# A change to a kernel

A Trainium2 kernel in raw Bass. Each change is traced through the code before it is run; then its result is given, and at the end why.

## The inputs

From the reference program:

~~~python
D_MODEL = 1024
BATCH = 1
SEQ = 512
DEPTH = 2
CHUNK = 64
LEFT_CHUNKS = 8
BAND_CHUNKS = LEFT_CHUNKS + 1
BAND_LEN = BAND_CHUNKS * CHUNK
HEAD_DIM = 64
MIX_A_WIDTH = D_MODEL // 2
MIX_B_WIDTH = D_MODEL - MIX_A_WIDTH
A_HEADS = MIX_A_WIDTH // HEAD_DIM
MAX_REL = 2 * CHUNK
SSM_GROUP = 16
SSM_GROUPS = MIX_B_WIDTH // SSM_GROUP
SSM_STATE = 64
DT_MIN = 1e-3
DT_MAX = 1e-1
C_WIDTH = D_MODEL
C_HEADS = C_WIDTH // HEAD_DIM
SB_BLOCK = 128
D_FF = -(-8 * D_MODEL // (3 * 256)) * 256
DEEPNORM_ALPHA = (2 * DEPTH) ** 0.25
DEEPNORM_BETA = (8 * DEPTH) ** -0.25
LN_EPS = 1e-5
N_EVEN = (DEPTH + 1) // 2
N_ODD = DEPTH // 2
EVEN_IN = 3 * MIX_A_WIDTH + MIX_B_WIDTH
ODD_IN = 3 * C_WIDTH
kernel_name = "hybrid_chunkattn_s5_stickbreak_deepnorm"
~~~

The reference program's inputs, by name, type and shape:

~~~text
x: float32 [1, 512, 1024]
even_w_in: float32 [1, 1024, 2048]
even_rel_bias: float32 [1, 8, 257]
ssm_lambda_re: float32 [1, 32, 64]
ssm_lambda_im: float32 [1, 32, 64]
ssm_b_re: float32 [1, 32, 64, 16]
ssm_b_im: float32 [1, 32, 64, 16]
ssm_c_re: float32 [1, 32, 16, 64]
ssm_c_im: float32 [1, 32, 16, 64]
ssm_d: float32 [1, 32, 16]
ssm_log_dt: float32 [1, 32]
ssm_glu_w: float32 [1, 512, 512]
ssm_glu_b: float32 [1, 512]
even_w_out: float32 [1, 1024, 1024]
odd_w_in: float32 [1, 1024, 3072]
odd_w_out: float32 [1, 1024, 1024]
ffn_w1: float32 [2, 1024, 2816]
ffn_w3: float32 [2, 1024, 2816]
ffn_w2: float32 [2, 2816, 1024]
ln_mix_g: float32 [2, 1024]
ln_mix_b: float32 [2, 1024]
ln_ffn_g: float32 [2, 1024]
ln_ffn_b: float32 [2, 1024]
~~~

## The kernel

This version passes the check below. Parts that the changes do not touch are left out, as marked.

~~~python
import math
from contextlib import ExitStack
import numpy as np
import concourse.bass as bass
from concourse import mybir
P = 128
D = 1024
S = 512
KT = D // P
NT = S // P
DFF = 2816
FT = DFF // P
WA = 512
AT = WA // P
HD = 64
A_HEADS = WA // HD
C_HEADS = D // HD
CHUNK = 64
MAX_REL = 2 * CHUNK
NREL = 2 * MAX_REL + 1
G, GI, PS = 32, 16, 64
PAIRS = G // 2
GQ = G // AT
PQ = PAIRS // AT
L = P // GI
NC = S // L
ALPHA = 4.0 ** 0.25
EPS = 1e-5
QSCALE = HD ** -0.5
MASKED = -1e30
WB = 1024
RAW = 3
WS = 5
TAIL = 4
ALU = mybir.AluOpType
ACT = mybir.ActivationFunctionType
F32 = mybir.dt.float32
F32R = mybir.dt.float32r
AX = mybir.AxisListType
# ... lines 40 to 42 left out
ROUNDER = 1.5 * 2.0 ** 23
PI_BELOW = 3.1415925
TRI = {0: 0, 1: 512, 3: 896, 2: 1024}
TRI_W = 1280
def build(nc, x, even_w_in, rel, lam_re, lam_im, b_re, b_im, c_re, c_im, d_skip, log_dt, glu_w, glu_b,
          even_w_out, odd_w_in, odd_w_out, w1, w3, w2, ln_mix_g, ln_mix_b, ln_ffn_g, ln_ffn_b, out):
    blocks = []
    def feature_tile(w, c0):
        blocks.append(w[:, c0:c0 + P].rearrange("(k p) n -> p k n", p=P))
    def row_tiles(w, r0, c0, cols):
        n = WB // cols
        blocks.append(w[r0:r0 + n * P, c0:c0 + cols].rearrange("(k p) n -> p k n", p=P))
# ... lines 55 to 63 left out
    GLU = len(blocks)
    for b in range(2):
        blocks.append(glu_w[0][:, b * 256:(b + 1) * 256].rearrange("(k p) n -> p k n", p=P))
    EOUT = len(blocks)
    for k in range(KT):
        row_tiles(ewo, k * P, 0, D)
    FFN = [len(blocks), 0]
    def ffn_blocks(layer):
        FFN[layer] = len(blocks)
        for m in range(FT):
            feature_tile(w1[layer], m * P)
            feature_tile(w3[layer], m * P)
        for k in range(FT):
            row_tiles(w2[layer], k * P, 0, D)
    ffn_blocks(0)
    OV = len(blocks)
    for k in range(KT):
        row_tiles(owi, k * P, 2 * D, D)
    OQK = len(blocks)
# ... lines 83 to 85 left out
    OOUT = len(blocks)
# ... lines 87 to 89 left out
    NBLK = len(blocks)
    ctx = ExitStack()
    with ctx:
        base = 16512
        fence = ctx.enter_context(nc.sbuf_tensor("fence", [P, (229344 - base) // 4], F32))
        at = [base]
        def put(name, shape, dt=F32, off=None):
            o = at[0] if off is None else off
            t = nc.alloc_sbuf_tensor_at(name, shape, dt, offset=o)
            size = (4 * int(np.prod(shape[1:])) + 31) // 32 * 32
            if off is None:
                at[0] += size
            return t, o + size
        def fixed(name, shape, dt=F32):
            return put(name, shape, dt)[0]
        raw = fixed("raw", [P, RAW, WB])
        whi = fixed("whi", [P, WS, WB], F32R)
        wlo = fixed("wlo", [P, WS, WB], F32R)
        xhi = fixed("xhi", [P, KT, S], F32R)
        xlo = fixed("xlo", [P, KT, S], F32R)
# ... lines 110 to 112 left out
        ghi = fixed("ghi", [P, FT, S], F32R)
        glo = fixed("glo", [P, FT, S], F32R)
        lnp = fixed("lnp", [P, 2, D])
        arena_end = at[0]
        ident = fixed("ident", [P, P])
# ... lines 118 to 122 left out
        mv = fixed("mv", [P, NT, 2])
        lns = fixed("lns", [P, NT, 4])
# ... lines 125 to 128 left out
        def even(name, shape, dt=F32):
            t, e[0] = put(name, shape, dt, e[0])
            assert e[0] <= arena_end, (name, e[0] - arena_end)
            return t
        pt = even("pt", [P, NT, S])
        bias = even("bias", [P, 2, S])
# ... lines 135 to 190 left out
        ps = ctx.enter_context(nc.psum_tensor("ps", [P, 8, S], F32))
        psf = ps[:].rearrange("p b n -> p (b n)")
        u_dram = nc.dram_tensor("u_scratch", (AT, P, S), F32, kind="Internal").ap()
        y_dram = nc.dram_tensor("y_scratch", (AT, P, S), F32, kind="Internal").ap()
        rel_dram = nc.dram_tensor("rel_scratch", (A_HEADS, 5 * P), F32, kind="Internal").ap()
        def sem(name):
            return ctx.enter_context(nc.semaphore(name))
        w_landed = [sem(f"w_landed{i}") for i in range(RAW)]
        w_hi, w_lo, w_used = sem("w_hi"), sem("w_lo"), sem("w_used")
# ... lines 200 to 203 left out
        turned, x_hi, x_ready = sem("turned"), sem("x_hi"), sem("x_ready")
# ... lines 205 to 220 left out
        s_done, s_biased, s_negmax, s_exp, p_ready, pt_done, pt_out, pv_done, ao_hi, ao_out = (
            sem(n) for n in ("s_done", "s_biased", "s_negmax", "s_exp", "p_ready", "pt_done", "pt_out",
                             "pv_done", "ao_hi", "ao_out"))
        ao_kept = sem("ao_kept")
        y_gelu, y_hi, y_ready, glu_done, glu_sig, ob_ready, ob_hi, mix_b = (
            sem(n) for n in ("y_gelu", "y_hi", "y_ready", "glu_done", "glu_sig", "ob_ready", "ob_hi", "mix_b"))
        acc_done, var_ready, std_ready, scale_ready, normed, h_ready, lnp_landed, h_landed = (
            sem(n) for n in ("acc_done", "var_ready", "std_ready", "scale_ready", "normed", "h_ready",
                             "lnp_landed", "h_landed"))
        silu_ready, g_ready, g_hi, g_lo = (sem(n) for n in ("silu_ready", "g_ready", "g_hi", "g_lo"))
        ov_out, oqk_out = sem("ov_out"), sem("oqk_out")
        z_done, l_ready, z_read, sp_raw, sp_masked, sp_hi, sp_lo, r_done, lw_ready, w_exp, w_ready, opv_done, o_out = (
            sem(n) for n in ("z_done", "l_ready", "z_read", "sp_raw", "sp_masked", "sp_hi", "sp_lo", "r_done", "lw_ready",
                             "w_exp", "w_ready", "opv_done", "o_out"))
# ... lines 235 to 237 left out
        ITEMS = [(hd, i) for hd in range(A_HEADS) for i in range(NT)]
        TICKS = len(ITEMS) + NT - 1
        STEPS = 7
        SSM_BANK = (7, 5)
        def ssm_steps(n):
            after = [(n // STEPS - 1, 5), (n // STEPS - 1, 6)] if n % STEPS == 0 else []
            now = [(n // STEPS, n % STEPS)] if n % STEPS < 5 else []
            return [(q, st) for q, st in after + now if 0 <= q < AT]
        def ssm_read(q, st):
            k = STEPS * q + st
            return ssm_out[k % 2], k // 2 + 1
        X_USED = 24
        def qk_of(n):
            return n // 4 + 2 if n % 4 == 3 and n // 4 + 2 < 2 * AT else None
        block = ctx.enter_context(nc.Block())
        @block.sync
        def _(sp_):
            eng = nc.sync
            issued = [0]
            def weights_upto(n):
                while issued[0] < min(n, NBLK):
                    b = issued[0]
                    if b >= RAW:
                        sp_.wait_ge(w_lo, b - RAW + 1)
                    src = blocks[b]
                    dst = raw[:, b % RAW, :].rearrange("p (k n) -> p k n", k=src.shape[1])
                    eng.dma_start(dst, src).then_inc(w_landed[b % RAW], 16)
                    issued[0] += 1
# ... lines 266 to 296 left out
            def load_bias(hd):
                if hd >= 2:
                    sp_.wait_ge(s_biased, NT * (hd - 1))
                src = bass.AP(rel_dram.tensor, hd * 5 * P, [[1, P], [1, S]])
                eng.dma_start(bias[:, hd % 2, :], src).then_inc(bias_landed[hd % 2], 16)
            def ssm_moves(steps):
                for q, s in steps:
# ... lines 304 to 313 left out
                    if s == 6:
                        sp_.wait_ge(*ssm_read(q, 5))
                        sp_.wait_ge(*ssm_read(q, 6))
                        eng.dma_start(y_dram[q], y8[:].rearrange("p g c -> p (g c)")).then_inc(y_stored, 16)
                        sp_.wait_ge(y_stored, 16 * (q + 1))
                        src = y_dram[q].rearrange("(t j) (g c) -> g j t c", t=L, g=GQ)
                        for g in range(GQ):
                            eng.dma_start(yT[GI * g:GI * (g + 1), q], src[g]).then_inc(y_landed[q], 16)
            sp_.wait_ge(rel_stored, 16)
            sp_.wait_ge(x_ready, NT)
            load_bias(0)
            load_bias(1)
# ... lines 326 to 332 left out
            def load_norm(n):
                for i, p in enumerate([(ln_mix_g, ln_mix_b), (ln_ffn_g, ln_ffn_b)][n % 2]):
                    eng.dma_start(lnp[:, i, :], p[n // 2].partition_broadcast(P)).then_inc(lnp_landed, 16)
            weights_upto(GLU + WS + RAW)
            sp_.wait_ge(pv_done, A_HEADS)
            sp_.wait_ge(s_biased, A_HEADS * NT)
            sp_.wait_ge(ssm_done, STEPS * AT)
            sp_.wait_ge(xs_ready, 2 * AT)
            sp_.wait_ge(toep_landed, 16 * L * AT)
            for t in range(NT):
                eng.dma_start(h[:, t, :], xt[t]).then_inc(h_landed, 16)
            load_norm(0)
            weights_upto(FFN[0] + 3)
            for n, upto in ((1, OV + 3), (2, FFN[1] + 3), (3, NBLK)):
                sp_.wait_ge(h_ready, NT * n)
                load_norm(n)
                weights_upto(upto)
            ot = out[0].rearrange("(t p) d -> t p d", p=P)
            for t in range(NT):
                sp_.wait_ge(h_ready, 3 * NT + t + 1)
                eng.dma_start(ot[t], h[:, t, :]).then_inc(out_stored, 16)
            sp_.wait_ge(out_stored, 16 * NT)
        @block.gpsimd
        def _(pool):
            eng = nc.gpsimd
            eng.memset(ident[:], 0.0).then_inc(const_zero, 1)
            eng.memset(ones[:].bitcast(F32), 1.0).then_inc(const_ready, 1)
            eng.memset(toep[:], 0.0).then_inc(const_ready, 1)
            eng.memset(xsr[:, :, 0:1], 0.0).then_inc(const_ready, 1)
            eng.memset(xsi[:, :, 0:1], 0.0).then_inc(const_ready, 1)
            pool.wait_ge(const_zero, 1)
            eng.affine_select(out=ident[:], in_=ident[:], compare_op=ALU.not_equal, fill=1.0, base=0,
                              pattern=[[-1, P]], channel_multiplier=1).then_inc(const_ready, 1)
            pool.wait_ge(const_ready, 5)
            eng.affine_select(out=tri[:], in_=ones[:].bitcast(F32), compare_op=ALU.is_gt, fill=0.0, base=0,
                              pattern=[[-1, P]], channel_multiplier=1).then_inc(const_ready, 1)
            split = [0]
            def lower_upto(n):
                while split[0] < min(n, NBLK):
                    b = split[0]
                    pool.wait_ge(w_hi, b + 1)
                    eng.tensor_tensor(wlo[:, b % WS, :], raw[:, b % RAW, :], whi[:, b % WS, :].bitcast(F32),
                                      ALU.subtract).then_inc(w_lo, 1)
                    split[0] += 1
            def mask(t, signal):
                for j in range(NT):
                    o = TRI[j]
                    eng.affine_select(out=t[:, o:o + P], in_=t[:, o:o + P], compare_op=ALU.is_gt, fill=0.0,
                                      base=0, pattern=[[1, P]], channel_multiplier=-1).then_inc(signal, 1)
            own = [0]
            def link(ins):
                own[0] += 1
                ins.then_inc(pool_self, 1)
                pool.wait_ge(pool_self, own[0])
            def sum_of_products(o_, a, b, c, d, op, signal, value):
                n = int(np.prod(o_.shape[1:]))
                t0, t1 = (gt[:, k, 0:n].rearrange("p (a b c) -> p a b c", b=o_.shape[2], c=GI) for k in range(2))
                eng.tensor_tensor(t0, a, b, ALU.mult).then_inc(pool_self, 1)
                own[0] += 1
                link(eng.tensor_tensor(t1, c, d, ALU.mult))
                eng.tensor_tensor(o_, t0, t1, op).then_inc(signal, 1)
                pool.wait_ge(signal, value)
            def build_in(q):
                if q:
                    pool.wait_ge(ssm_done, STEPS * (q - 1) + 2)
                pq = slice(q * PQ, (q + 1) * PQ)
                sh = (P, PQ, L, GI)
                b_r = bbr[:, pq].unsqueeze(2).broadcast_to(sh)
                b_i = bbi[:, pq].unsqueeze(2).broadcast_to(sh)
                a_r, a_i = (pw[:, k, pq, 0:L].unsqueeze(3).broadcast_to(sh) for k in range(2))
                sum_of_products(wnr[:], b_r, a_r, b_i, a_i, ALU.subtract, wn_ready, 2 * q + 1)
                sum_of_products(wni[:], b_r, a_i, b_i, a_r, ALU.add, wn_ready, 2 * q + 2)
            def build_out(q):
                if q:
                    pool.wait_ge(ssm_done, STEPS * q)
                pq = slice(q * PQ, (q + 1) * PQ)
                for half in range(2):
                    lo = half * (L // 2)
                    n = L // 2 + half
                    sh = (P, PQ, n, GI)
                    c_r = cr[:, pq].unsqueeze(2).broadcast_to(sh)
                    c_i = nci[:, pq].unsqueeze(2).broadcast_to(sh)
                    a_r, a_i, a_n = (pw[:, k, pq, lo:lo + n].unsqueeze(3).broadcast_to(sh) for k in range(3))
                    sum_of_products(cxr[:, :, lo:lo + n], c_r, a_r, c_i, a_i, ALU.add, cx_ready,
                                    4 * q + 2 * half + 1)
                    sum_of_products(cxi[:, :, lo:lo + n], c_r, a_n, c_i, a_r, ALU.add, cx_ready,
                                    4 * q + 2 * half + 2)
            lower_upto(2 * AT + 2)
            pool.wait_ge(tables_ready, 1)
            build_in(0)
            lower_upto(2 * AT + 3)
# ... lines 424 to 426 left out
                if n % STEPS == 2 and n // STEPS + 1 < AT:
                    build_in(n // STEPS + 1)
                if n and n % STEPS == 0 and n // STEPS < AT:
                    build_out(n // STEPS)
                if qk_of(n) is not None:
                    lower_upto(2 * AT + qk_of(n) + 5)
            lower_upto(OQK + WS)
            for hd in range(C_HEADS + 1):
                lower_upto(OQK + min(hd, C_HEADS - 1) + WS)
                if hd < C_HEADS:
                    pool.wait_ge(sp_raw, hd + 1)
                    mask(sp, sp_masked)
                if hd:
                    pool.wait_ge(w_exp, hd)
                    mask(wt[:, (hd - 1) % 3], w_ready)
            lower_upto(NBLK)
        @block.scalar
        def _(act):
            eng = nc.scalar
            rounded = [0]
            own = [0]
            def upper_upto(n):
                while rounded[0] <= min(n, NBLK - 1):
                    b = rounded[0]
                    act.wait_ge(w_landed[b % RAW], 16 * (b // RAW + 1))
                    if b >= WS:
                        act.wait_ge(w_used, b - WS + 1)
                    eng.copy(whi[:, b % WS, :], raw[:, b % RAW, :]).then_inc(w_hi, 1)
                    rounded[0] += 1
            def link(ins):
                own[0] += 1
                ins.then_inc(act_self, 1)
                act.wait_ge(act_self, own[0])
            def upper_x(n, t):
                act.wait_ge(turned, NT * n + t + 1)
                eng.copy(xhi[:, :, t * P:(t + 1) * P],
                         psf[:, 2 * t * S:2 * (t + 1) * S].rearrange("p (k n) -> p k n", k=KT)).then_inc(x_hi, 1)
            act.wait_ge(lam_landed, 48)
            eng.activation(dt2[:], dt2[:], ACT.Exp).then_inc(dt_ready, 1)
# ... lines 466 to 510 left out
            def qk_out(n):
                if n % 2 == 0:
                    project_out(AT + n, qT[:, n // 2, :].rearrange("p (t n) -> p t n", n=P)[:, :, ::-1], QSCALE)
                else:
                    project_out(AT + n, kT[:, n // 2, :])
# ... lines 516 to 521 left out
            def softmax_exp(n):
                w = (ITEMS[n][1] + 1) * P
                act.wait_ge(s_negmax, n + 1)
                eng.activation(sc[:, n % 3, 0:w], sc[:, n % 3, 0:w], ACT.Exp, bias=sm[:, n % 3, 1:2],
                               accum_out=sm[:, n % 3, 2:3]).then_inc(s_exp, 1)
            def turned_out(n):
                hd, i = ITEMS[n]
                act.wait_ge(pt_done, n + 1)
                if hd and i == 0:
                    act.wait_ge(pv_done, hd)
                eng.copy(pt[:, 0:i + 1, i * P:(i + 1) * P],
                         ps[:, 2 + n % 2, 0:(i + 1) * P].rearrange("p (j n) -> p j n", n=P)[:, :, ::-1]).then_inc(
                             pt_out, 1)
            def pair_keep(j):
                act.wait_ge(pv_done, 2 * j + 2)
                eng.copy(kept[:, j, :], ps[:, 6, :]).then_inc(ao_kept, 1)
            def pair_upper(j):
                if j < 2:
                    act.wait_ge(ao_kept, j + 1)
                else:
                    act.wait_ge(pv_done, 2 * j + 2)
                act.wait_ge(w_used, GLU)
                eng.copy(xhi[:, j, :], kept[:, j, :] if j < 2 else ps[:, 6, :]).then_inc(ao_hi, 1)
# ... lines 545 to 569 left out
            for m in range(AT):
                if m % 2:
                    act.wait_ge(w_used, GLU + m // 2 + 1)
                else:
                    act.wait_ge(glu_done, m // 2 + 1)
                if m >= 2:
                    act.wait_ge(ob_ready, m - 1)
                eng.activation(sg[:, m % 2, :], ps[:, 4 + m % 2, :], ACT.Sigmoid,
                               bias=glub[:, m:m + 1]).then_inc(glu_sig, 1)
                act.wait_ge(ob_ready, m + 1)
                eng.copy(xhi[:, AT + m, :].rearrange("p (c t) -> p c t", t=L),
                         gt[:, m % 2, :].rearrange("p (t c) -> p c t", t=L)).then_inc(ob_hi, 1)
            def norm(n, first):
                for t in range(NT + 1):
                    if t < NT:
                        act.wait_ge(var_ready, NT * n + t + 1)
                        eng.activation(lns[:, t, 1:2], lns[:, t, 0:1], ACT.Sqrt).then_inc(std_ready, 1)
                        act.wait_ge(scale_ready, NT * n + t + 1)
                        eng.activation(h[:, t, :], h[:, t, :], ACT.Identity, bias=lns[:, t, 3:4],
                                       scale=lns[:, t, 2:3]).then_inc(normed, 1)
                    if t and n < 3:
                        upper_x(n + 1, t - 1)
            def product(first, nk):
                for k in range(nk):
                    upper_upto(first + k)
            def ffn(layer):
                f = FFN[layer]
                for m in range(FT):
                    upper_upto(f + 2 * m + 4)
                    c = layer * FT + m
                    act.wait_ge(w_used, f + 2 * m + 1)
                    if m >= 2:
                        act.wait_ge(g_ready, c - 1)
                    eng.activation(sg[:, m % 2, :], ps[:, 2 * (m % 2), :], ACT.Silu).then_inc(silu_ready, 1)
                    upper_upto(f + 2 * m + 5)
                    act.wait_ge(g_ready, c + 1)
                    eng.copy(ghi[:, m, :], gt[:, m % 2, :]).then_inc(g_hi, 1)
                product(f + 2 * FT, FT)
            product(EOUT, KT)
# ... lines 609 to 614 left out
            upper_upto(OQK + 3)
            act.wait_ge(w_used, OV + KT)
            for t in range(NT):
                eng.copy(ov[:, t, :], psf[:, 2 * t * S:2 * (t + 1) * S]).then_inc(ov_out, 1)
            def stick_logs(hd):
                act.wait_ge(z_done, hd + 1)
                if hd:
                    act.wait_ge(z_read, hd)
                link(eng.activation(lg[:], psf[:, 0:TRI_W], ACT.Abs))
                link(eng.activation(lg[:], lg[:], ACT.Exp, scale=-1.0))
                eng.activation(lg[:], lg[:], ACT.Ln, bias=1.0).then_inc(l_ready, 1)
            def stick_upper(hd):
                act.wait_ge(sp_masked, NT * (hd + 1))
                if hd:
                    act.wait_ge(r_done, hd)
                eng.copy(sphi[:], sp[:]).then_inc(sp_hi, 1)
            def stick_exp(hd):
                act.wait_ge(lw_ready, hd + 1)
                eng.activation(wt[:, hd % 3], wt[:, hd % 3], ACT.Exp).then_inc(w_exp, 1)
            def oqk_outs(n):
                upper_upto(OQK + n + 4)
                act.wait_ge(w_used, OQK + n + 1)
                if n % 2 == 0:
                    eng.mul(oq[:, n // 2, :], ps[:, 6, :], QSCALE).then_inc(oqk_out, 1)
                else:
                    eng.copy(ok[:, n // 2, :], ps[:, 6, :]).then_inc(oqk_out, 1)
            def pair_out(j):
                act.wait_ge(opv_done, 2 * j + 2)
                eng.copy(oq[:, j, :], ps[:, 7, :]).then_inc(o_out, 1)
            def mix_upper(j):
                act.wait_ge(o_out, j + 1)
                eng.copy(xhi[:, j, :], oq[:, j, :]).then_inc(omix_hi, 1)
            for n in range(2):
                oqk_outs(n)
            stick_logs(0)
            for hd in range(C_HEADS):
                if hd + 2 < C_HEADS:
                    oqk_outs(hd + 2)
                stick_upper(hd)
# ... lines 654 to 669 left out
        def _(dve):
            eng = nc.vector
            own = [0]
            def count(ins):
                own[0] += 1
                ins.then_inc(dve_self, 1)
            def settle():
                dve.wait_ge(dve_self, own[0])
            def link(ins):
                count(ins)
                settle()
            def tt(o_, a, b, op):
                return eng.tensor_tensor(o_, a, b, op)
            def lower_x(n, t):
                dve.wait_ge(x_hi, NT * n + t + 1)
                cols = slice(t * P, (t + 1) * P)
                tt(xlo[:, :, cols], psf[:, 2 * t * S:2 * (t + 1) * S].rearrange("p (k n) -> p k n", k=KT),
                   xhi[:, :, cols].bitcast(F32), ALU.subtract).then_inc(x_ready, 1)
            def products4(a_r, a_i, b_r, b_i, n, shape):
                v4 = [t[:, 0:n] if len(shape) == 1 else
                      t[:, 0:n].rearrange("p (a b) -> p a b", b=shape[-1]) if len(shape) == 2 else
                      t[:, 0:n].rearrange("p (a b c) -> p a b c", b=shape[-2], c=shape[-1]) for t in t4]
                for o_, (a, b) in zip(v4, ((a_r, b_r), (a_i, b_i), (a_r, b_i), (a_i, b_r))):
                    count(tt(o_, a, b, ALU.mult))
                settle()
                return v4
            def cmul(o_r, o_i, a_r, a_i, b_r, b_i, n, shape):
                v4 = products4(a_r, a_i, b_r, b_i, n, shape)
                count(tt(o_r, v4[0], v4[1], ALU.subtract))
                count(tt(o_i, v4[2], v4[3], ALU.add))
                settle()
# ... lines 701 to 704 left out
            def q_(i):
                return pl[:, i, :]
            def q2(i):
                return pl[:, i, :].rearrange("a (b p) -> a b p", b=2)
# ... lines 709 to 767 left out
            def wide(i, n):
                return par[:, i, :].unsqueeze(2).broadcast_to((P, PAIRS, n))
# ... lines 770 to 811 left out
                def flat(t):
                    return t[:].rearrange("p a c -> p (a c)")
# ... lines 814 to 862 left out
            def normalised(n):
                w = (ITEMS[n][1] + 1) * P
                dve.wait_ge(s_exp, n + 1)
                link(eng.reciprocal(sm[:, n % 3, 3:4], sm[:, n % 3, 2:3]))
                eng.tensor_scalar(sc[:, n % 3, 0:w], sc[:, n % 3, 0:w], sm[:, n % 3, 3:4], None,
                                  ALU.mult).then_inc(p_ready, 1)
            def pair_lower(j):
                dve.wait_ge(ao_hi, j + 1)
                tt(xlo[:, j, :], kept[:, j, :] if j < 2 else ps[:, 6, :], xhi[:, j, :].bitcast(F32), ALU.subtract).then_inc(ao_out, 1)
# ... lines 872 to 880 left out
            for q in range(AT):
                dve.wait_ge(y_hi, q + 1)
                tt(ylo[:, q, :], yT[:, q].rearrange("p t c -> p (t c)"), yhi[:, q, :].bitcast(F32),
                   ALU.subtract).then_inc(y_ready, 1)
            for m in range(AT):
                dve.wait_ge(glu_sig, m + 1)
# ... lines 887 to 889 left out
                tt(xlo[:, AT + m, :].rearrange("p (c t) -> p c t", t=L),
                   gt[:, m % 2, :].rearrange("p (t c) -> p c t", t=L),
                   xhi[:, AT + m, :].rearrange("p (c t) -> p c t", t=L).bitcast(F32), ALU.subtract).then_inc(mix_b, 1)
            def norm(n):
                dve.wait_ge(lnp_landed, 32 * (n + 1))
                def statistics(t):
                    if t < NT - 1:
                        dve.wait_ge(acc_done, (NT - 1) * n + t + 1)
                    else:
                        dve.wait_ge(w_used, (EOUT + KT, FFN[0] + 3 * FT, OOUT + KT, FFN[1] + 3 * FT)[n])
                    link(eng.scalar_tensor_tensor(out=h[:, t, :], in0=h[:, t, :], scalar=ALPHA,
                                                  in1=psf[:, 2 * t * S:2 * (t + 1) * S], op0=ALU.mult, op1=ALU.add))
                    for c in range(2):
                        count(eng.bn_stats(stats[:, t, c, :], h[:, t, c * S:(c + 1) * S]))
                    settle()
                    link(eng.bn_aggr(mv[:, t, :], stats[:, t].rearrange("p a b -> p (a b)")))
                    eng.tensor_scalar(lns[:, t, 0:1], mv[:, t, 1:2], EPS, None, ALU.add).then_inc(var_ready, 1)
                def scales(t):
                    dve.wait_ge(std_ready, NT * n + t + 1)
                    link(eng.reciprocal(lns[:, t, 2:3], lns[:, t, 1:2]))
                    eng.tensor_scalar(lns[:, t, 3:4], mv[:, t, 0:1], -1.0, lns[:, t, 2:3],
                                      ALU.mult, ALU.mult).then_inc(scale_ready, 1)
                def gain(t):
                    dve.wait_ge(normed, NT * n + t + 1)
                    link(tt(h[:, t, :], h[:, t, :], lnp[:, 0, :], ALU.mult))
                    tt(h[:, t, :], h[:, t, :], lnp[:, 1, :], ALU.add).then_inc(h_ready, 1)
                for t in range(NT + 1):
                    if t < NT:
                        statistics(t)
                        scales(t)
                    if t:
                        gain(t - 1)
                    if n < 3 and t >= 2:
                        lower_x(n + 1, t - 2)
                if n < 3:
                    lower_x(n + 1, NT - 1)
            def ffn(layer):
                for m in range(FT):
                    c = layer * FT + m
                    dve.wait_ge(silu_ready, c + 1)
                    dve.wait_ge(w_used, FFN[layer] + 2 * m + 2)
                    if m >= 2:
                        dve.wait_ge(g_lo, c - 1)
                    tt(gt[:, m % 2, :], ps[:, 2 * (m % 2) + 1, :], sg[:, m % 2, :], ALU.mult).then_inc(g_ready, 1)
                    dve.wait_ge(g_hi, c + 1)
                    tt(glo[:, m, :], gt[:, m % 2, :], ghi[:, m, :].bitcast(F32), ALU.subtract).then_inc(g_lo, 1)
            dve.wait_ge(h_landed, 16 * NT)
            norm(0)
            ffn(0)
            norm(1)
            def stick_plus(hd):
                dve.wait_ge(l_ready, hd + 1)
                if hd:
                    dve.wait_ge(sp_lo, hd)
                eng.scalar_tensor_tensor(out=sp[:], in0=psf[:, 0:TRI_W], scalar=0.0, in1=lg[:], op0=ALU.max,
                                         op1=ALU.add).then_inc(sp_raw, 1)
                if hd >= 3:
                    dve.wait_ge(opv_done, hd - 2)
                eng.scalar_tensor_tensor(out=wt[:, hd % 3], in0=psf[:, 0:TRI_W], scalar=0.0, in1=lg[:],
                                         op0=ALU.min, op1=ALU.subtract).then_inc(z_read, 1)
            def stick_lower(hd):
                dve.wait_ge(sp_hi, hd + 1)
                tt(splo[:], sp[:], sphi[:].bitcast(F32), ALU.subtract).then_inc(sp_lo, 1)
            def stick_weight(hd):
                dve.wait_ge(r_done, hd + 1)
                dve.wait_ge(z_read, hd + 1)
                tt(wt[:, hd % 3], wt[:, hd % 3], psf[:, 3 * S:3 * S + TRI_W], ALU.subtract).then_inc(lw_ready, 1)
# ... lines 957 to 969 left out
        def _(pe):
            eng = nc.tensor
            def three(o_, w_hi_, w_lo_, x_hi_, x_lo_, start, stop):
                eng.matmul(o_, w_hi_, x_hi_, start=start, stop=False)
                eng.matmul(o_, w_hi_, x_lo_, start=False, stop=False)
                return eng.matmul(o_, w_lo_, x_hi_, start=False, stop=stop)
            def feature_major(b, o_, hi, lo, nk=KT, col=0, cols=P):
                pe.wait_ge(w_lo, b + 1)
                wh = whi[:, b % WS, :].rearrange("p (k n) -> p k n", k=nk)
                wl = wlo[:, b % WS, :].rearrange("p (k n) -> p k n", k=nk)
                c = slice(col, col + P)
                for k in range(nk):
                    mm = three(o_, wh[:, k, c], wl[:, k, c], hi[:, k, :], lo[:, k, :], k == 0, k == nk - 1)
                return mm
            def token_rows(b, k, r, width, hi, lo, t, bank, n_half, start, stop):
                c = slice(t * P, (t + 1) * P)
                for half in range(n_half):
                    w = slice(r * width + half * S, r * width + half * S + S)
                    o_ = ps[:, bank + half, :]
                    eng.matmul(o_, hi[:, k, c], whi[:, b % WS, w], start=start, stop=False)
                    eng.matmul(o_, hi[:, k, c], wlo[:, b % WS, w], start=False, stop=False)
                    mm = eng.matmul(o_, lo[:, k, c], whi[:, b % WS, w], start=False, stop=stop)
                return mm
            def token_major(first, nk, hi, lo, ready=None, order=(0, 1, 2, 3), before=None):
                for k in range(nk - TAIL):
                    pe.wait_ge(w_lo, first + k + 1)
                    if ready:
                        ready(k)
                    for t in order:
                        if k == 0 and before:
                            before(t)
                        mm = token_rows(first + k, k, 0, D, hi, lo, t, 2 * t, 2, k == 0, False)
                    mm.then_inc(w_used, 1)
                for t in range(NT):
                    for k in range(nk - TAIL, nk):
                        if t == 0:
                            pe.wait_ge(w_lo, first + k + 1)
                            if ready:
                                ready(k)
                        mm = token_rows(first + k, k, 0, D, hi, lo, t, 2 * t, 2, False, k == nk - 1)
                        if t == NT - 1 and k < nk - 1:
                            mm.then_inc(w_used, 1)
                    if t < NT - 1:
                        mm.then_inc(acc_done, 1)
                mm.then_inc(w_used, 1)
                return mm
            def turn(n, t):
                for k in range(KT):
                    mm = eng.transpose(psf[:, 2 * t * S + k * P:2 * t * S + (k + 1) * P],
                                       h[:, t, k * P:(k + 1) * P], ident[:])
                mm.then_inc(turned, 1)
            pe.wait_ge(const_ready, 5)
            for t in range(NT):
                pe.wait_ge(x_landed[t], 16)
                turn(0, t)
            pe.wait_ge(x_ready, NT)
            def project(n, b):
                if n >= 2:
                    pe.wait_ge(proj_out, n - 1)
                mm = feature_major(b, ps[:, 4 + n % 2, :], xhi, xlo)
                mm.then_inc(w_used, 1)
            project(0, 0)
            pe.wait_ge(pl_ready, 1)
# ... lines 1033 to 1052 left out
            def qk_part(n, part):
                b = 2 * AT + n
                if part == 0:
                    pe.wait_ge(proj_out, 3 if n == 0 else AT + n if n > 1 else 1)
                    pe.wait_ge(w_lo, b + 1)
                for k in (2 * part, 2 * part + 1):
                    c = slice(k * P, (k + 1) * P)
                    mm = three(ps[:, 6 if n == 1 else 4, :], whi[:, b % WS, c], wlo[:, b % WS, c], xhi[:, k, :],
                               xlo[:, k, :], k == 0, k == KT - 1)
                if part == 3:
                    mm.then_inc(w_used, 1)
# ... lines 1064 to 1113 left out
            def scores(n):
                hd, i = ITEMS[n]
                rows = slice((hd % 2) * HD, (hd % 2 + 1) * HD)
                if i == 0 and hd % 2 == 0:
                    pe.wait_ge(proj_out, AT + hd + 2)
                if n >= 2:
                    pe.wait_ge(s_biased, n - 1)
                eng.matmul(ps[:, n % 2, 0:(i + 1) * P], qT[rows, hd // 2, i * P:(i + 1) * P],
                           kT[rows, hd // 2, 0:(i + 1) * P], start=True, stop=True).then_inc(s_done, 1)
            def turn_probs(n):
                hd, i = ITEMS[n]
                pe.wait_ge(p_ready, n + 1)
                if n >= 2:
                    pe.wait_ge(pt_out, n - 1)
                for j in range(i + 1):
                    mm = eng.transpose(ps[:, 2 + n % 2, j * P:(j + 1) * P], sc[:, n % 3, j * P:(j + 1) * P], ident[:])
                mm.then_inc(pt_done, 1)
            def head_out(hd):
                rows = slice((hd % 2) * HD, (hd % 2 + 1) * HD)
                pe.wait_ge(pt_out, NT * (hd + 1))
                if hd in (2, 4):
                    pe.wait_ge(ao_kept, hd // 2)
                if hd == 6:
                    pe.wait_ge(ao_out, hd // 2)
                for j in range(NT):
                    mm = eng.matmul(ps[rows, 6, j * P:S], v[:, j, hd * HD:(hd + 1) * HD], pt[:, j, j * P:S],
                                    start=(j == 0), stop=(j == NT - 1))
                mm.then_inc(pv_done, 1)
# ... lines 1142 to 1152 left out
            for m in range(AT):
# ... lines 1154 to 1156 left out
                mm = feature_major(b, ps[:, 4 + m % 2, :], yhi, ylo, nk=AT, col=(m % 2) * P)
                mm.then_inc(w_used if m % 2 else glu_done, 1)
            pe.wait_ge(ao_out, A_HEADS // 2)
            def mix_ready(k):
                if k >= AT:
                    pe.wait_ge(mix_b, k - AT + 1)
            def glu_banks_read(t):
                if t == 2:
                    pe.wait_ge(glu_sig, AT)
            token_major(EOUT, KT, xhi, xlo, mix_ready, (0, 1, 3, 2), glu_banks_read)
            def turns(n):
                for t in range(NT):
                    pe.wait_ge(h_ready, NT * (n - 1) + t + 1)
                    turn(n, t)
                pe.wait_ge(x_ready, NT * (n + 1))
            def ffn(layer):
                f = FFN[layer]
                for m in range(FT):
                    c = layer * FT + m
                    for part in range(2):
                        b = f + 2 * m + part
                        if m >= 2 and part == 0:
                            pe.wait_ge(g_ready, c - 1)
                        mm = feature_major(b, ps[:, 2 * (m % 2) + part, :], xhi, xlo)
                        mm.then_inc(w_used, 1)
                def ready(k):
                    pe.wait_ge(g_lo, layer * FT + k + 1)
                def before(t):
                    if t == 0:
                        pe.wait_ge(g_ready, (layer + 1) * FT)
                token_major(f + 2 * FT, FT, ghi, glo, ready, order=(2, 3, 0, 1), before=before)
            turns(1)
            ffn(0)
            turns(2)
            for k in range(KT):
                pe.wait_ge(w_lo, OV + k + 1)
                for t in range(NT):
                    mm = token_rows(OV + k, k, 0, D, xhi, xlo, t, 2 * t, 2, k == 0, k == KT - 1)
                mm.then_inc(w_used, 1)
            pe.wait_ge(ov_out, NT)
            def oqk(n):
                if n:
                    pe.wait_ge(oqk_out, n)
                b = OQK + n
                mm = feature_major(b, ps[:, 6, :], xhi, xlo)
                mm.then_inc(w_used, 1)
            def stick_scores(hd):
                rows = slice((hd % 2) * HD, (hd % 2 + 1) * HD)
                j_ = hd // 2
                pe.wait_ge(oqk_out, 2 * j_ + 2)
                if hd:
                    pe.wait_ge(z_read, hd)
                for j in range(NT):
                    mm = eng.matmul(psf[:, TRI[j]:TRI[j] + (NT - j) * P], ok[rows, j_, j * P:(j + 1) * P],
                                    oq[rows, j_, j * P:S], start=True, stop=True)
                mm.then_inc(z_done, 1)
            def stick_sums(hd):
                pe.wait_ge(sp_lo, hd + 1)
                if hd:
                    pe.wait_ge(lw_ready, hd)
                for j in range(NT):
                    for j2 in range(j, NT):
                        o_ = psf[:, 3 * S + TRI[j] + (j2 - j) * P:3 * S + TRI[j] + (NT - j) * P]
                        cols = slice(TRI[j2], TRI[j2] + (NT - j2) * P)
                        w = tri if j2 == j else ones
                        eng.matmul(o_, w[:], sphi[:, cols], start=(j2 == j), stop=False)
                        mm = eng.matmul(o_, w[:], splo[:, cols], start=False, stop=(j2 == NT - 1))
                mm.then_inc(r_done, 1)
            def stick_out(hd):
                rows = slice((hd % 2) * HD, (hd % 2 + 1) * HD)
                pe.wait_ge(w_ready, NT * (hd + 1))
                if hd >= 2 and hd % 2 == 0:
                    pe.wait_ge(o_out, hd // 2)
                for j in range(NT):
                    mm = eng.matmul(ps[rows, 7, j * P:S], ov[:, j, hd * HD:(hd + 1) * HD],
                                    wt[:, hd % 3, TRI[j]:TRI[j] + (NT - j) * P], start=(j == 0), stop=(j == NT - 1))
                mm.then_inc(opv_done, 1)
# ... lines 1234 to 1241 left out
                    stick_scores(hd + 1)
                stick_sums(hd)
                if hd:
                    stick_out(hd - 1)
            stick_out(C_HEADS - 1)
            pe.wait_ge(omix, KT)
            token_major(OOUT, KT, xhi, xlo)
            turns(3)
            ffn(1)
_INS = ["x", "even_w_in", "even_rel_bias", "ssm_lambda_re", "ssm_lambda_im", "ssm_b_re", "ssm_b_im", "ssm_c_re",
        "ssm_c_im", "ssm_d", "ssm_log_dt", "ssm_glu_w", "ssm_glu_b", "even_w_out", "odd_w_in", "odd_w_out",
        "ffn_w1", "ffn_w3", "ffn_w2", "ln_mix_g", "ln_mix_b", "ln_ffn_g", "ln_ffn_b"]
def kernel(**inputs):
    import concourse.bacc as _bacc
# ... lines 1256 to 1258 left out
    for name in _INS:
        a = np.ascontiguousarray(inputs[name])
        arrays[f"in_{name}"] = a
        args.append(nc.dram_tensor(f"in_{name}", a.shape, mybir.dt.from_np(a.dtype), kind="ExternalInput").ap())
    out = nc.dram_tensor("out", (1, S, D), F32, kind="ExternalOutput").ap()
# ... lines 1264 to 1267 left out
~~~

## The check

Each version is built for the chip and then run in the instruction-level simulator with its race detector on. The run must end, and the outputs must be finite and agree with the reference within bounds. A version can fail by a data race, a semaphore race, a deadlock, NaN or inf, wrong values, a read of memory that it has not written, or a refusal by the build. The simulator fills memory that was never written with NaN and refuses most reads of bytes that still belong to an earlier tile. The race detector takes semaphore waits and drains, with what follows from them, as order. Queue order serves between TensorE's matmuls and transposes, except in the row-tile case below; on another engine it does not order a compute instruction's write after an earlier compute instruction's read, whatever the distance. It also counts as data races, when nothing orders them, two engines on one PSUM bank and 32-partition quadrant, reads included; two matmuls from different row tiles of one tiling mode into one bank and quadrant; and two Pool instructions in which different Q7 cores both read or both write the same 16 partitions, the cores being counted from each operand's start partition. A wait on an engine's compute instruction covers its earlier compute instructions. Most reads of SBUF or PSUM bytes last written under another tensor's name are refused, padding included.

## Change 1, to the kernel above

~~~diff
--- before.py
+++ after.py
@@ -224,8 +224,8 @@
         ao_kept = sem("ao_kept")
         y_gelu, y_hi, y_ready, glu_done, glu_sig, ob_ready, ob_hi, mix_b = (
             sem(n) for n in ("y_gelu", "y_hi", "y_ready", "glu_done", "glu_sig", "ob_ready", "ob_hi", "mix_b"))
-        acc_done, var_ready, std_ready, scale_ready, normed, h_ready, lnp_landed, h_landed = (
-            sem(n) for n in ("acc_done", "var_ready", "std_ready", "scale_ready", "normed", "h_ready",
+        acc_done, var_ready, std_ready, rstd_ready, h_ready, h_last, lnp_landed, h_landed = (
+            sem(n) for n in ("acc_done", "var_ready", "std_ready", "rstd_ready", "h_ready", "h_last",
                              "lnp_landed", "h_landed"))
         silu_ready, g_ready, g_hi, g_lo = (sem(n) for n in ("silu_ready", "g_ready", "g_hi", "g_lo"))
         ov_out, oqk_out = sem("ov_out"), sem("oqk_out")
@@ -342,14 +342,18 @@
             for t in range(NT):
                 eng.dma_start(h[:, t, :], xt[t]).then_inc(h_landed, 16)
             load_norm(0)
-            weights_upto(FFN[0] + 3)
-            for n, upto in ((1, OV + 3), (2, FFN[1] + 3), (3, NBLK)):
-                sp_.wait_ge(h_ready, NT * n)
+            weights_upto(FFN[0] + WS)
+            for n, upto in ((1, OV + WS), (2, FFN[1] + WS), (3, NBLK)):
+                sp_.wait_ge(h_ready, (NT - 1) * n)
+                sp_.wait_ge(h_last, n)
                 load_norm(n)
                 weights_upto(upto)
             ot = out[0].rearrange("(t p) d -> t p d", p=P)
             for t in range(NT):
-                sp_.wait_ge(h_ready, 3 * NT + t + 1)
+                if t < NT - 1:
+                    sp_.wait_ge(h_ready, 3 * (NT - 1) + t + 1)
+                else:
+                    sp_.wait_ge(h_last, 4)
                 eng.dma_start(ot[t], h[:, t, :]).then_inc(out_stored, 16)
             sp_.wait_ge(out_stored, 16 * NT)
         @block.gpsimd
@@ -430,6 +434,18 @@
                     build_out(n // STEPS)
                 if qk_of(n) is not None:
                     lower_upto(2 * AT + qk_of(n) + 5)
+            def norm(n, f):
+                lower_upto(f + 1)
+                for t in range(NT - 1):
+                    if t == NT - 2:
+                        lower_upto(f + 2)
+                    pool.wait_ge(rstd_ready, (NT - 1) * n + t + 1)
+                    if t == 0:
+                        pool.wait_ge(lnp_landed, 32 * (n + 1))
+                    eng.scalar_tensor_tensor(out=h[:, t, :], in0=h[:, t, :], scalar=lns[:, t, 2:3], in1=lnp[:, 1, :],
+                                             op0=ALU.mult, op1=ALU.add).then_inc(h_ready, 1)
+            norm(0, FFN[0])
+            norm(1, OV)
             lower_upto(OQK + WS)
             for hd in range(C_HEADS + 1):
                 lower_upto(OQK + min(hd, C_HEADS - 1) + WS)
@@ -439,7 +455,8 @@
                 if hd:
                     pool.wait_ge(w_exp, hd)
                     mask(wt[:, (hd - 1) % 3], w_ready)
-            lower_upto(NBLK)
+            norm(2, FFN[1])
+            norm(3, NBLK)
         @block.scalar
         def _(act):
             eng = nc.scalar
@@ -579,16 +596,20 @@
                 act.wait_ge(ob_ready, m + 1)
                 eng.copy(xhi[:, AT + m, :].rearrange("p (c t) -> p c t", t=L),
                          gt[:, m % 2, :].rearrange("p (t c) -> p c t", t=L)).then_inc(ob_hi, 1)
-            def norm(n, first):
-                for t in range(NT + 1):
-                    if t < NT:
-                        act.wait_ge(var_ready, NT * n + t + 1)
-                        eng.activation(lns[:, t, 1:2], lns[:, t, 0:1], ACT.Sqrt).then_inc(std_ready, 1)
-                        act.wait_ge(scale_ready, NT * n + t + 1)
-                        eng.activation(h[:, t, :], h[:, t, :], ACT.Identity, bias=lns[:, t, 3:4],
-                                       scale=lns[:, t, 2:3]).then_inc(normed, 1)
-                    if t and n < 3:
-                        upper_x(n + 1, t - 1)
+            def norm(n, f):
+                def std(t):
+                    act.wait_ge(var_ready, NT * n + t + 1)
+                    eng.activation(lns[:, t, 1:2], lns[:, t, 0:1], ACT.Sqrt).then_inc(std_ready, 1)
+                for t in range(NT - 1):
+                    std(t)
+                    if n < 3 and t < 2:
+                        upper_x(n + 1, t)
+                upper_upto(f + 3)
+                std(NT - 1)
+                if n < 3:
+                    upper_upto(f + 4)
+                    upper_x(n + 1, 2)
+                    upper_x(n + 1, 3)
             def product(first, nk):
                 for k in range(nk):
                     upper_upto(first + k)
@@ -904,25 +925,24 @@
                     settle()
                     link(eng.bn_aggr(mv[:, t, :], stats[:, t].rearrange("p a b -> p (a b)")))
                     eng.tensor_scalar(lns[:, t, 0:1], mv[:, t, 1:2], EPS, None, ALU.add).then_inc(var_ready, 1)
-                def scales(t):
+                def centre(t):
+                    link(eng.scalar_tensor_tensor(out=h[:, t, :], in0=h[:, t, :], scalar=mv[:, t, 0:1],
+                                                  in1=lnp[:, 0, :], op0=ALU.subtract, op1=ALU.mult))
                     dve.wait_ge(std_ready, NT * n + t + 1)
-                    link(eng.reciprocal(lns[:, t, 2:3], lns[:, t, 1:2]))
-                    eng.tensor_scalar(lns[:, t, 3:4], mv[:, t, 0:1], -1.0, lns[:, t, 2:3],
-                                      ALU.mult, ALU.mult).then_inc(scale_ready, 1)
-                def gain(t):
-                    dve.wait_ge(normed, NT * n + t + 1)
-                    link(tt(h[:, t, :], h[:, t, :], lnp[:, 0, :], ALU.mult))
-                    tt(h[:, t, :], h[:, t, :], lnp[:, 1, :], ALU.add).then_inc(h_ready, 1)
-                for t in range(NT + 1):
-                    if t < NT:
-                        statistics(t)
-                        scales(t)
-                    if t:
-                        gain(t - 1)
-                    if n < 3 and t >= 2:
-                        lower_x(n + 1, t - 2)
+                    if t < NT - 1:
+                        eng.reciprocal(lns[:, t, 2:3], lns[:, t, 1:2]).then_inc(rstd_ready, 1)
+                    else:
+                        link(eng.reciprocal(lns[:, t, 2:3], lns[:, t, 1:2]))
+                        eng.scalar_tensor_tensor(out=h[:, t, :], in0=h[:, t, :], scalar=lns[:, t, 2:3],
+                                                 in1=lnp[:, 1, :], op0=ALU.mult, op1=ALU.add).then_inc(h_last, 1)
+                for t in range(NT):
+                    statistics(t)
+                    centre(t)
+                    if n < 3 and 1 <= t <= 2:
+                        lower_x(n + 1, t - 1)
                 if n < 3:
-                    lower_x(n + 1, NT - 1)
+                    lower_x(n + 1, 2)
+                    lower_x(n + 1, 3)
             def ffn(layer):
                 for m in range(FT):
                     c = layer * FT + m
@@ -990,7 +1010,18 @@
                     eng.matmul(o_, hi[:, k, c], wlo[:, b % WS, w], start=False, stop=False)
                     mm = eng.matmul(o_, lo[:, k, c], whi[:, b % WS, w], start=False, stop=stop)
                 return mm
-            def token_major(first, nk, hi, lo, ready=None, order=(0, 1, 2, 3), before=None):
+            def turn(n, t):
+                for k in range(KT):
+                    mm = eng.transpose(psf[:, 2 * t * S + k * P:2 * t * S + (k + 1) * P],
+                                       h[:, t, k * P:(k + 1) * P], ident[:])
+                mm.then_inc(turned, 1)
+            def turn_normed(n, t):
+                if t < NT - 1:
+                    pe.wait_ge(h_ready, (NT - 1) * (n - 1) + t + 1)
+                else:
+                    pe.wait_ge(h_last, n)
+                turn(n, t)
+            def token_major(first, nk, hi, lo, norm_n, ready=None, order=(0, 1, 2, 3), before=None):
                 for k in range(nk - TAIL):
                     pe.wait_ge(w_lo, first + k + 1)
                     if ready:
@@ -1009,15 +1040,12 @@
                         mm = token_rows(first + k, k, 0, D, hi, lo, t, 2 * t, 2, False, k == nk - 1)
                         if t == NT - 1 and k < nk - 1:
                             mm.then_inc(w_used, 1)
+                        if t >= 2 and k == nk - TAIL and norm_n < 3:
+                            turn_normed(norm_n + 1, t - 2)
                     if t < NT - 1:
                         mm.then_inc(acc_done, 1)
                 mm.then_inc(w_used, 1)
                 return mm
-            def turn(n, t):
-                for k in range(KT):
-                    mm = eng.transpose(psf[:, 2 * t * S + k * P:2 * t * S + (k + 1) * P],
-                                       h[:, t, k * P:(k + 1) * P], ident[:])
-                mm.then_inc(turned, 1)
             pe.wait_ge(const_ready, 5)
             for t in range(NT):
                 pe.wait_ge(x_landed[t], 16)
@@ -1163,19 +1191,38 @@
             def glu_banks_read(t):
                 if t == 2:
                     pe.wait_ge(glu_sig, AT)
-            token_major(EOUT, KT, xhi, xlo, mix_ready, (0, 1, 3, 2), glu_banks_read)
-            def turns(n):
-                for t in range(NT):
-                    pe.wait_ge(h_ready, NT * (n - 1) + t + 1)
-                    turn(n, t)
+            token_major(EOUT, KT, xhi, xlo, 0, mix_ready, (0, 1, 3, 2), glu_banks_read)
+            def overlapped(n, parts):
+                pe.wait_ge(x_ready, NT * n + 2)
+                for i, part in enumerate(parts):
+                    part(0)
+                    if i in (1, 2):
+                        turn_normed(n, i + 1)
                 pe.wait_ge(x_ready, NT * (n + 1))
+                for part in parts:
+                    part(1)
             def ffn(layer):
                 f = FFN[layer]
-                for m in range(FT):
+                def half_unit(m, part):
+                    b = f + 2 * m + part
+                    wh = whi[:, b % WS, :].rearrange("p (k n) -> p k n", k=KT)
+                    wl = wlo[:, b % WS, :].rearrange("p (k n) -> p k n", k=KT)
+                    def run(half):
+                        c = slice(half * 2 * P, (half + 1) * 2 * P)
+                        if half == 0:
+                            pe.wait_ge(w_lo, b + 1)
+                        for k in range(KT):
+                            mm = three(ps[:, 2 * m + part, c], wh[:, k], wl[:, k], xhi[:, k, c], xlo[:, k, c],
+                                       k == 0, k == KT - 1)
+                        if half:
+                            mm.then_inc(w_used, 1)
+                    return run
+                overlapped(2 * layer + 1, [half_unit(m, part) for m in range(2) for part in range(2)])
+                for m in range(2, FT):
                     c = layer * FT + m
                     for part in range(2):
                         b = f + 2 * m + part
-                        if m >= 2 and part == 0:
+                        if part == 0:
                             pe.wait_ge(g_ready, c - 1)
                         mm = feature_major(b, ps[:, 2 * (m % 2) + part, :], xhi, xlo)
                         mm.then_inc(w_used, 1)
@@ -1184,15 +1231,21 @@
                 def before(t):
                     if t == 0:
                         pe.wait_ge(g_ready, (layer + 1) * FT)
-                token_major(f + 2 * FT, FT, ghi, glo, ready, order=(2, 3, 0, 1), before=before)
-            turns(1)
+                token_major(f + 2 * FT, FT, ghi, glo, 2 * layer + 1, ready, order=(2, 3, 0, 1), before=before)
             ffn(0)
-            turns(2)
-            for k in range(KT):
-                pe.wait_ge(w_lo, OV + k + 1)
-                for t in range(NT):
-                    mm = token_rows(OV + k, k, 0, D, xhi, xlo, t, 2 * t, 2, k == 0, k == KT - 1)
-                mm.then_inc(w_used, 1)
+            def v_part(k):
+                def run(half):
+                    if half == 0:
+                        pe.wait_ge(w_lo, OV + k + 1)
+                    for t in (2 * half, 2 * half + 1):
+                        mm = token_rows(OV + k, k, 0, D, xhi, xlo, t, 2 * t, 2, k == 0, k == KT - 1)
+                    if half:
+                        mm.then_inc(w_used, 1)
+                return run
+            overlapped(2, [v_part(k) for k in range(KT // 2)])
+            for k in range(KT // 2, KT):
+                for half in range(2):
+                    v_part(k)(half)
             pe.wait_ge(ov_out, NT)
             def oqk(n):
                 if n:
@@ -1245,8 +1298,7 @@
                     stick_out(hd - 1)
             stick_out(C_HEADS - 1)
             pe.wait_ge(omix, KT)
-            token_major(OOUT, KT, xhi, xlo)
-            turns(3)
+            token_major(OOUT, KT, xhi, xlo, 2)
             ffn(1)
 _INS = ["x", "even_w_in", "even_rel_bias", "ssm_lambda_re", "ssm_lambda_im", "ssm_b_re", "ssm_b_im", "ssm_c_re",
         "ssm_c_im", "ssm_d", "ssm_log_dt", "ssm_glu_w", "ssm_glu_b", "even_w_out", "odd_w_in", "odd_w_out",
~~~

### Trace

1. Hunks in order.
- Semaphores: `scale_ready` and `normed` go, `rstd_ready` and `h_last` come.
- SP: prefetch to `+ WS`, waits on `h_ready` (3 per norm) and `h_last` (1 per norm), last output tile on `h_last`.
- Pool: new `norm` lowers weight blocks and finishes `h` tiles 0 to 2.
- - ACT: `norm` takes square roots, rounds blocks up to f+3 and then up to f+4, and copies `xhi`; it no longer writes `h`.
- DVE: `centre` writes `h`; tile 3 is finished on DVE; `lower_x` moves.
- PE: turns 0 and 1 move into the `token_major` tail, turns 2 and 3 into `overlapped`. The first FFN units and half of V are split by token halves.

2. Arithmetic. `centre` gives (h − mean)·gain, and the second op multiplies by `lns[:, t, 2:3]` and adds `lnp[:, 1, :]`. That equals the old formula reordered. `mv` is linked after `bn_aggr`, and both `bn_stats` are settled before `h` is overwritten. The Pool operands are all SBUF, start at partition 0 and are same-shaped, so the core mapping is constant. The Trainium skill bars Pool only from PSUM here; it does not say whether this opcode form is available on Pool.

3. Who writes what Pool reads? `lns[2]` comes from the reciprocal that increments `rstd_ready`, and `centre` was linked before it. `lnp` is covered by `lnp_landed, 32 * (n + 1)`. On reuse, SP waits `h_ready` 3n and `h_last` n before `load_norm(n)`. These cover Pool's reads of `lnp[1]`, and DVE's reads through linked `centre` and the last op. The `lnp` overwrite is closed.

4. Counts. Norm n=0 gives `h_ready` 1..3 and `h_last` 1; n=3 gives 10..12 and 4. `turn_normed(1, 0)` waits 1, `turn_normed(3, 1)` waits 3·2+2=8, and `turn_normed(3, 3)` waits `h_last` 3. Output waits are 10, 11, 12 and `h_last` 4. Each semaphore has one producing engine, so no mixed increments meet a wait.

5. Tail of `token_major`, n=0. At t=2, k=4, PE writes t=2's products, then waits `h_ready` 1 and turns tile 0 into banks 0 and 1. Has DVE finished reading them? `statistics(0)` precedes `centre(0)`, `rstd_ready` 1 and Pool's `h_ready` 1, so yes. At t=3, k=4, tile 1 goes to banks 2 and 3 likewise. The accumulators of t=2 and t=3 sit in banks 4 to 7, so the transpose flags clear no live group. `acc_done` stays on the last k's matmul, and `w_used` still counts one per block.

6. Are `xhi` and `xlo` overwritten too early in EOUT and OOUT, where they are still operands? `upper_x(n+1, 0)` writes columns 0:128 after `turned`. PE's remaining reads are `hi[:, k, c]` with c at t=2 and t=3, columns 256:512. Tile 1 likewise writes only 128:256. Waiting on `turned` covers earlier PE instructions, so disjoint columns and that wait close it. `lower_x` follows `x_hi`.

7. Cycle through ACT, DVE, Pool and PE. ACT std(0) feeds DVE `rstd_ready` 1, then Pool tile 0, PE turn 0 and `upper_x(0)`; then std(1), the same chain, and `upper_x(1)`; then std(2). DVE runs centre(1) before lower_x(0), and std(1) needs `upper_x(0)` but not lower_x(0). No cycle arises in this part.

8. Weights in the cycle. Pool begins with `lower_upto(f + 1)`, needing `w_hi` f+1, so block f must be rounded before ACT blocks in `upper_x(n+1, 0)`. The printed `product(EOUT, KT)` ends at f−1; so does the FFN product before OV. The calls of ACT's `norm` are left out, so what they round before it is unseen. Rounding f needs `w_used` f−4, which the first four of the last eight blocks supply before any new turn wait. Rounding f+1 before std(0) would need f−3, which comes only at t=3, behind turn 0. The margin is exactly one block; the printed lines neither prove nor refute it.

9. Given block f: Pool finishes tiles 0 and 1, then needs `w_hi` f+2. ACT reaches `upper_upto(f + 3)` after std(2). Blocks f+1, f+2 and f+3 need `w_used` f−3, f−2 and f−1, all issued at t=3 without Pool tile 2. DMA f+3 needs `w_lo` f+1, and SP goes as far as f+4, whose wait is f+2. Pool then finishes tile 2. std(3) comes after f+3, and f+4 needs `w_used` f, the end of the section. No cycle.

10. `overlapped(1, …)`. x_ready 6 clears banks 0 to 3. Parts write banks 0, 1, 2, 3 in columns 0:256; turn 2 follows part 1 and uses banks 4 and 5; turn 3 follows part 2 and uses banks 6 and 7. Part 1 needs `w_lo` f+2, supplied before Pool tile 2. Part 2 needs f+3, supplied when Pool goes on into the next norm's `lower_upto`. Part 3 needs f+4, rounded before std(3). Turn 3 needs `h_last`, whose chain waits on none of these parts. x_ready 8 precedes every second half.

11. Can the second half's `start` destroy the first? The PSUM page of the Trainium skill says that it clears the bits of the whole bank, not data. The first half's sum is complete by then, so its columns stay. `w_used` fires only on the second half, keeping four blocks resident in five slots; f+4 takes the fifth.

12. V: parts k=0..3 for t=0,1 accumulate in banks 0 to 3, one group per bank. Second halves use banks 4 to 7 after x_ready 12, and blocks 4..7 then run both halves. Each bank starts once at k=0 and stops at k=7. OV+5 needs `w_used` OV+1, given by block 0's second half.

13. FFN remainder: m=2 waits `g_ready` c−1, which covers DVE's and ACT's reads of banks 0 and 1. The down product begins with banks 4 to 7, whose transposes were read before x_ready. For n=3, f=NBLK is clamped in both lowering loops, and `norm_n < 3` skips turns.

14. Reuse of `h` and `lns` in the next norm: Pool's write of `h` reaches DVE through `h_ready`, `turned`, `x_hi` and `lower_x`, and PE's read is in that chain too. `lns[2]` is rewritten only after the same chain. SBUF and semaphore totals do not grow.

15. Weighing: no data race, bank conflict or numeric change was found. The riskiest new access is the tail transpose into banks just read, closed by `pe.wait_ge(h_ready, …)` after `statistics`. What remains is a possible deadlock if the unseen ACT callers do not round exactly block f before norm. Pool's explicit split into f+1 and f+2 matches a caller that does. The forecast is a pass, with that reservation.

Verdict before the run: it passes the check (chance of passing: 68 in 100).

### Result

The version was refused by the build.

~~~text
ValueError: I-896: Engine Pool is invalid for TensorScalarPtr instruction. Must be DVE. A scalar_tensor_tensor runs only on the Vector engine (DVE), and the compiler refuses the program. Use nc.vector.scalar_tensor_tensor
  line 1316, in kernel: build(nc, *args, out)
  line 359, in build: @block.gpsimd
  line 447, in _: norm(0, FFN[0])
  line 445, in norm: eng.scalar_tensor_tensor(out=h[:, t, :], in0=h[:, t, :], scalar=lns[:, t, 2:3], in1=lnp[:, 1, :],
~~~

## Trying a fix

The message refuses `eng.scalar_tensor_tensor(out=h[:, t, :], ...)` at line 445, reached through `norm(0, FFN[0])` at line 447 inside `@block.gpsimd` at line 359. There `eng` is `nc.gpsimd`, while the error says that this form, TensorScalarPtr, runs only on DVE. The change set it off by adding this line to the new Pool `norm`; the printed `scalar_tensor_tensor` calls elsewhere are on `nc.vector`. A repair has to form `h * lns[:, t, 2:3] + lnp[:, 1, :]` on Pool from operations it accepts, with one `h_ready` increment per tile. `sum_of_products` already uses Pool `tensor_tensor` with broadcast operands, so a multiply and an add serve. The add reads the product, so the multiply goes through `link`. Moving the work to DVE would discard the change's purpose.

~~~diff
--- before.py
+++ after.py
@@ -443,6 +443,6 @@
                     if t == 0:
                         pool.wait_ge(lnp_landed, 32 * (n + 1))
-                    eng.scalar_tensor_tensor(out=h[:, t, :], in0=h[:, t, :], scalar=lns[:, t, 2:3], in1=lnp[:, 1, :],
-                                             op0=ALU.mult, op1=ALU.add).then_inc(h_ready, 1)
+                    link(eng.tensor_tensor(h[:, t, :], h[:, t, :], lns[:, t, 2:3].broadcast_to((P, D)), ALU.mult))
+                    eng.tensor_tensor(h[:, t, :], h[:, t, :], lnp[:, 1, :], ALU.add).then_inc(h_ready, 1)
             norm(0, FFN[0])
             norm(1, OV)
~~~

Both new operations are Pool `tensor_tensor`, a form the passing kernel uses. `link` orders the add after the multiply and keeps `own` in step with `pool_self`. `h_ready` still rises three times per norm and covers both reads and writes; no space is added. Remaining risks are the broadcast of a one-element slice and a deadlock or race that the build refusal hid, above all in the left-out callers of ACT's `norm`. A pass is likely. Chance of passing: 83 in 100.

The patched version passed the check.

The run confirms that Pool accepts both `tensor_tensor` calls, the broadcast of `lns[:, t, 2:3]` included, and that no deadlock or race lay behind the refusal; the patched version was not run on a chip. The patch cures the fault for the check. It gives up the single fused Pool operation, and `link` adds only the order needed. "A repair has to form" the whole expression "on Pool" is too strong: ACT could do the scaling.

## Why change 1 failed

The deciding rule comes from the build's message: a `scalar_tensor_tensor` runs only on the Vector engine. Before the change, ACT's `activation` with `scale` and `bias` normalised `h`, and DVE applied `lnp` with two `tensor_tensor` calls, so Pool had no part in it.

On a chip. The build refuses this version, so no program exists and nothing reaches a chip.

The trace in hindsight. Step 2 went wrong. It checked Pool's operands for memory, start partition and shape, raised the question of whether Pool has this opcode form, and left it open. Its "same-shaped" is also false: `lns[:, t, 2:3]` is one column per partition beside the `D` columns of `h[:, t, :]`, although all the operands cover the same 128 partitions, so the core mapping does hold. Step 15 dropped it and named a possible deadlock as the remaining doubt, with 68 for a pass.

The printed code gave a strong hint, though not the rule itself. Every printed Pool instruction of the passing kernel is a `memset`, an `affine_select` or a two-input `tensor_tensor`. Each printed `scalar_tensor_tensor` there stands under `eng = nc.vector`, in `statistics` and twice in `stick_plus`. The new pairing of opcode and engine was therefore visible. It was an open legality question on an instruction built unconditionally, and it should have outweighed the scheduling doubt of step 8.

The counts in step 4 hold. The refused version was never run. The patched version ran to its end with the same block order in Pool's and ACT's `norm`, so the deadlock that steps 8 and 15 held open did not occur there.

To carry over. When a change moves an operation to another engine, check first that this engine accepts that opcode: a `scalar_tensor_tensor` on Pool is refused by the build, while an all-SBUF float32 `tensor_tensor` multiply or add there, with all operands starting at partition 0, is accepted.
